# A change to a kernel

A Trainium2 kernel in Tile. Each change is traced through the code before it is run; then its result is given, and at the end why.

## The inputs

From the reference program:

~~~python
D_MODEL = 1024
BATCH = 1
SEQ = 1024
DEPTH = 1
GRID_W = 64
CTX_LEN = 256
D_MIX = D_MODEL
SSD_WIDTH = D_MIX // 2
SSD_HEADDIM = 64
SSD_HEADS = SSD_WIDTH // SSD_HEADDIM
SSD_GROUPS = 2
HEADS_PER_GROUP = SSD_HEADS // SSD_GROUPS
SSD_STATE = 128
SSD_CONV = 3
SSD_CHUNK = 128
XBC_WIDTH = SSD_WIDTH + 2 * SSD_GROUPS * SSD_STATE
FNET_WIDTH = D_MIX // 4
FNET_GROUPS = 4
FNET_GDIM = FNET_WIDTH // FNET_GROUPS
POOL_WINDOWS = (2, 4, 8, 16)
POOL_WIDTH = D_MIX // 4
POOL_GDIM = POOL_WIDTH // len(POOL_WINDOWS)
D_FF = 256 * ((8 * D_MODEL // 3 + 255) // 256)
FFN_CONV = 3
OFF_Z = 0
OFF_XBC = OFF_Z + SSD_WIDTH
OFF_DT = OFF_XBC + XBC_WIDTH
OFF_FNET = OFF_DT + 2 * SSD_HEADS
OFF_POOL = OFF_FNET + FNET_WIDTH
N_IN = OFF_POOL + POOL_WIDTH
ALPHA = (2.0 * DEPTH) ** 0.25
BETA = (8.0 * DEPTH) ** -0.25
EPS = 1e-6
kernel_name = "hybrid_ssd_fourier_pool_convffn_prefix"
~~~

The reference program's inputs, by name, type and shape:

~~~text
x: float32 [1, 1024, 1024]
c: float32 [1, 1024]
ctx: float32 [1, 256, 1024]
c_ctx: float32 [1024]
w_ada: float32 [1, 1024, 6144]
b_ada: float32 [1, 6144]
w_in: float32 [1, 1024, 2064]
ssd_conv_w: float32 [1, 3, 1024]
ssd_conv_b: float32 [1, 1024]
ssd_dt_bias: float32 [1, 2, 8]
ssd_a_log: float32 [1, 2, 8]
ssd_d: float32 [1, 8]
ssd_norm_w: float32 [1, 512]
fnet_w: float32 [1, 4, 64, 64]
pool_w: float32 [1, 4, 64, 64]
pool_scale: float32 [1, 256]
w_out: float32 [1, 1024, 1024]
ln1_g: float32 [1, 1024]
ln1_b: float32 [1, 1024]
ffn_w_up: float32 [1, 1024, 5632]
ffn_conv_w: float32 [1, 3, 3, 5632]
ffn_conv_b: float32 [1, 5632]
ffn_w_down: float32 [1, 2816, 1024]
ln2_g: float32 [1, 1024]
ln2_b: float32 [1, 1024]
~~~

## The kernel

This version passes the check below. Parts that the changes do not touch are left out, as marked.

~~~python
import math
from contextlib import ExitStack
import concourse.bass as bass
import concourse.tile as tile
from concourse import mybir
from concourse._compat import with_exitstack
F32 = mybir.dt.float32
F32R = mybir.dt.float32r
AF = mybir.ActivationFunctionType
ALU = mybir.AluOpType
PSUM = bass.MemoryType.PSUM
P = 128
D = 1024
T = 1024
NT = T // P
KD = D // P
NCTX = 256
DFF = 2816
NPAIR = DFF // P
ALPHA = 2.0 ** 0.25
EPS = 1e-6
def rev_ap(t, hi, n):
    a = t[:, hi : hi + 1]
    return bass.AP(a.tensor, a.offset, [list(a.ap[0]), [-1, n]])
@with_exitstack
# ... lines 26 to 30 left out
):
    nc = tc.nc
    V, S, G, TE = nc.vector, nc.scalar, nc.gpsimd, nc.tensor
    dbg = dbg or {}
    def dump(name, ap):
        if name in dbg:
            nc.sync.dma_start(dbg[name], ap)
    x, ctx_in = x[0], ctx_in[0]
    w_ada, b_ada, w_in, w_out = w_ada[0], b_ada, w_in[0], w_out[0]
    w_up, w_down = ffn_w_up[0], ffn_w_down[0]
    cp = ctx.enter_context(tc.tile_pool(name="cp", bufs=1))
    hp = ctx.enter_context(tc.tile_pool(name="hp", bufs=1))
    ps = ctx.enter_context(tc.tile_pool(name="ps", bufs=1, space=PSUM))
    sm = ctx.enter_context(tc.tile_pool(name="sm", bufs=2))
    qp = ctx.enter_context(tc.tile_pool(name="qp", bufs=1))
    slx = ExitStack()
    sl = slx.enter_context(tc.tile_pool(name="sl", bufs=1))
    def psa(name):
        return ps.tile([P, 1024], F32, tag="A", name=name, bufs=3)
    def psb(name):
        return ps.tile([P, 512], F32, tag="B", name=name, bufs=2)
    def qt(tag, name, shape=(P, 1024), dt=F32):
        return qp.tile(list(shape), dt, tag=tag, name=name)
    rings = {"raw": ("wr0", "wr1"), "W": ("W0", "W1"), "EM": ("EM0", "EM1"), "wp": ("w0", "w1")}
    turn = {}
    def ring(key, name, shape=(P, 1024), dt=F32):
        i = turn[key] = turn.get(key, -1) + 1
        return qt(rings[key][i % len(rings[key])], name, shape, dt)
    def half(tag, name, shape=(P, 512), dt=F32):
        return sl.tile(list(shape), dt, tag=tag, name=name, bufs=2)
    mat = cp.tile([P, 4, P], F32, name="mat")
    nc.sync.dma_start(mat, k_mat)
    ident, tri_f, tri_b, ones = mat[:, 0, :], mat[:, 1, :], mat[:, 2, :], mat[:, 3, :]
    prow = qt("q15", "prow", [P, P])
    V.memset(prow, 0.0)
    r0 = 0
    for src in (c, c_ctx, ssd_conv_w, ssd_conv_b, ssd_norm_w, pool_scale, b_ada[:, 0:2048]):
        v = src
        while len(v.shape) > 1 and v.shape[0] == 1:
            v = v[0]
        v = v.rearrange("t (r q) -> (t r) q", q=P) if len(v.shape) == 2 else v.rearrange("(r q) -> r q", q=P)
        n = v.shape[0]
        nc.sync.dma_start(prow[r0 : r0 + n, :], v)
        r0 += n
    tp = psb("prow_t")
    TE.transpose(tp[:, :P], prow, ident)
    col = cp.tile([P, 70], F32, name="col")
    V.tensor_copy(col, tp[:, :70])
    V.tensor_scalar(col[:, 62:70], col[:, 62:70], 1.0, None, op0=ALU.add)
    sil = cp.tile([P, KD, 32], F32, tag="sil", name="sil")
# ... lines 81 to 83 left out
    def cw(tap, tl):
        return col[:, 16 + tap * 8 + tl : 17 + tap * 8 + tl]
    def cb(tl):
        return col[:, 40 + tl : 41 + tl]
    def htile(tag, name):
        return hp.tile([P, KD, 512], F32R, tag=tag, name=name)
    def newton(r, v, n, name):
        t = sm.tile([P, n], F32, tag=f"rt{n}", name=f"{name}_t")
        V.tensor_tensor(t, r, r, op=ALU.mult)
        V.tensor_tensor(t, t, v, op=ALU.mult)
        V.tensor_scalar(t, t, -0.5, 1.5, op0=ALU.mult, op1=ALU.add)
        q = sm.tile([P, n], F32, tag=f"rq{n}", name=f"{name}_q")
        V.tensor_tensor(q, r, t, op=ALU.mult)
        return q
    def rstd(var, n, name, scale=1.0):
        v = sm.tile([P, n], F32, tag=f"rv{n}", name=f"{name}_v")
        V.tensor_scalar(v, var, scale, EPS, op0=ALU.mult, op1=ALU.add)
        s = sm.tile([P, n], F32, tag=f"rs{n}", name=f"{name}_s")
        S.activation(s, v, AF.Sqrt)
        r = sm.tile([P, n], F32, tag=f"rr{n}", name=f"{name}_r")
        V.reciprocal(r, s)
        return newton(r, v, n, name)
    def ln_stats(srcs, name):
        n = len(srcs)
        mv = sm.tile([P, n, 2], F32, tag=f"bmv{n}", name=f"{name}_mv")
        for i, src in enumerate(srcs):
            st = sm.tile([P, 2, 6], F32, tag="bst", name=f"{name}_st{i}")
            for j in range(2):
                V.bn_stats(st[:, j, :], src[:, j * 512 : (j + 1) * 512])
            V.bn_aggr(mv[:, i, :], st)
        r = rstd(mv[:, :, 1], n, name)
        nmr = sm.tile([P, n], F32, tag=f"nmr{n}", name=f"{name}_nmr")
        V.scalar_tensor_tensor(nmr, mv[:, :, 0], -1.0, r, op0=ALU.mult, op1=ALU.mult)
        return mv[:, :, 0], r, nmr
    def mod_transpose(xns, c0, name):
        n = len(xns)
        w, kk = n * P, 8 // n
        pt = psa(name)
        for k in range(kk):
            for i, xn in enumerate(xns):
                TE.transpose(pt[:, k * w + i * P : k * w + i * P + P], xn[:, (c0 + k) * P : (c0 + k + 1) * P], ident)
        return pt
    def mod_split(pt, n, c0, sc, sh, hi, lo, tmps, lo_eng):
        w, kk = n * P, 8 // n
        per = 512 // w
        for h in range(2):
            k0 = c0 + h * per
            tmp = tmps()
            a = hi(k0, k0 + per)
            for k in range(per):
                src = pt[:, (h * per + k) * w : (h * per + k + 1) * w]
                S.activation(a[:, k, :], src, AF.Identity, bias=sh(k0 + k), scale=sc(k0 + k))
                V.tensor_scalar(tmp[:, k * w : k * w + w], src, sc(k0 + k), sh(k0 + k), op0=ALU.mult, op1=ALU.add)
            lo_eng().tensor_tensor(lo(k0, k0 + per), tmp[:, 0:512].rearrange("p (k n) -> p k n", n=w), a.bitcast(F32),
                                   op=ALU.subtract)
    def cycle(*items):
        st = [-1]
        def nxt():
            st[0] += 1
            return items[st[0] % len(items)]
        return nxt
    def split(raw, hi, lo, eng=None):
        S.activation(hi, raw, AF.Identity)
        (eng or G).tensor_tensor(lo, raw, hi.bitcast(F32), op=ALU.subtract)
    ZW = 264
    def wraw(name):
        return ring("raw", name, [P, 4, ZW])
    wtags = cycle(("wh0", "wl0"), ("wh1", "wl1"))
    def wblock(c0, name, tags=None):
        raw = wraw(f"{name}_r")
        rv = raw[:].rearrange("p a b -> p (a b)")[:, 0:1024].rearrange("p (k n) -> p k n", n=P)
        nc.sync.dma_start(rv, w_in[:, c0 : c0 + P].rearrange("(k p) n -> p k n", p=P))
        th, tl = tags or wtags()
        wh, wl = qt(th, f"{name}_h", [P, KD, P], F32R), qt(tl, f"{name}_l", [P, KD, P], F32R)
        split(rv, wh[:], wl[:])
        return wh, wl
    def zload(j, q):
        raw = wraw(f"zb{j}{q}_r")
        rows = w_in[q * 512 : (q + 1) * 512, :].rearrange("(k p) n -> p k n", p=P)
        if j == 0:
            nc.sync.dma_start(raw[:, :, 0:16], rows[:, :, 1536:1552])
            nc.sync.dma_start(raw[:, :, 16:ZW], rows[:, :, 0:248])
        else:
            nc.sync.dma_start(raw, rows[:, :, 248:512])
        return raw
    def zsplit(j, q, raw, tags):
        wh, wl = qt(tags[0], f"zb{j}{q}_h", [P, 4, ZW], F32R), qt(tags[1], f"zb{j}{q}_l", [P, 4, ZW], F32R)
        split(raw[:], wh[:], wl[:])
        return wh, wl
    xr = {}
    def load_x(t):
        xr[t] = qt(f"q{t}", f"xr{t}")
        nc.sync.dma_start(xr[t], x[t * P : (t + 1) * P, :])
    wa = {}
    watag = cycle(*(f"q{i}" for i in range(8, 14)))
    def load_wa(hf, kk):
        wa[hf, kk] = qt(watag(), f"wa{hf}{kk}", [P, 2, 512])
        src = w_ada[kk * P : (kk + 1) * P, 0:2048].rearrange("p (s n) -> p s n", s=2)
        nc.sync.dma_start(wa[hf, kk], src[:, :, hf * 512 : hf * 512 + 512])
    zb = {}
    for t in range(4):
        load_x(t)
    zr = [zload(0, q) for q in range(2)]
    for kk in range(KD):
        load_wa(0, kk)
    for q in range(2):
        zb[0, q] = zsplit(0, q, zr[q], wtags())
    for kk in range(KD):
        load_wa(1, kk)
    for t in range(4, 8):
        load_x(t)
    zr = [zload(1, q) for q in range(2)]
    for q in range(2):
        zb[1, q] = zsplit(1, q, zr[q], (f"X{2 * q}", f"X{2 * q + 1}"))
    ctxr = [qt(f"q{14 + a}", f"ctxr{a}") for a in range(2)]
    for a in range(2):
        nc.sync.dma_start(ctxr[a], ctx_in[a * P : (a + 1) * P, :])
    hh = [htile("H0", "hh0"), htile("H1", "hh1")]
    hl = [htile("H2", "hl0"), htile("H3", "hl1")]
    ada1 = sl.tile([P, 2, 8, 2], F32, name="ada1")
    def ada_half(hf):
        pm = psb(f"pm{hf}")
        for kk in range(KD):
            for s in range(2):
                TE.matmul(pm[32 * s : 32 * s + 32, :], sil[:, kk, :], wa[hf, kk][:, s, :], start=kk == 0,
                          stop=kk == KD - 1)
        arow = half("xw", f"arow{hf}")
        V.tensor_copy(arow[0:64, :], pm[0:64, :])
        pcol = psb(f"pcol{hf}")
        for q in range(4):
            TE.transpose(pcol[:, q * 64 : q * 64 + 64], arow[0:64, q * P : q * P + P], ident[0:64, 0:64])
        f = slice(hf * 4, hf * 4 + 4)
        pcv = pcol[:, 0:256].rearrange("p (q s j) -> p s q j", s=2, j=32)
        bias = col[:, 54:70].rearrange("p (s f) -> p s f", s=2)[:, :, f]
        V.tensor_tensor(ada1[:, :, f, :], pcv[:, :, :, 0:2], bias.unsqueeze(3).broadcast_to([P, 2, 4, 2]), op=ALU.add)
    tmps = cycle(lambda: half("xw", "ht"), lambda: half("bc", "ht"))
    def latents(gi, c0s):
        for c0 in c0s:
            pt = mod_transpose([xr[4 * gi + i] for i in range(4)], c0, f"h{gi}_{c0}")
            mod_split(pt, 4, c0, lambda k: ada1[:, 1, k, 0:1], lambda k: ada1[:, 0, k, 0:1],
                      lambda a, b: hh[gi][:, a:b, :], lambda a, b: hl[gi][:, a:b, :], lambda: tmps()(),
                      cycle(G, V, G))
    def norm(dst, src, mu, r, nmr, i, eng):
        if eng is S:
            S.activation(dst, src, AF.Identity, bias=nmr[:, i : i + 1], scale=r[:, i : i + 1])
        else:
            eng.tensor_scalar(dst, src, mu[:, i : i + 1], r[:, i : i + 1], op0=ALU.subtract, op1=ALU.mult)
    st = ln_stats([xr[t] for t in range(4)], "ln1_0")
    for i in range(4):
        norm(xr[i], xr[i], *st, i, V)
    def d3(name):
        return sl.tile([P, 10, 16], F32, name=name)
    dtr = sl.tile([P, 10, 16], F32, tag="dtr", name="dtr")
    zs = nc.dram_tensor("z_scratch", [T, 512], F32, kind="Internal").ap()
    def dt_perm(ap):
        return ap.rearrange("p (d g h) -> p d g h", d=2, g=2)
    def dt_out(tl):
        return dtr[:, tl, :].rearrange("p (g d h) -> p d g h", d=2, g=2)
    def zmm(pt, j, t, k, first, last):
        wh, wl = zb[j, k // 4]
        ah = hh[t // 4][:, k, (t % 4) * P : (t % 4 + 1) * P]
        al = hl[t // 4][:, k, (t % 4) * P : (t % 4 + 1) * P]
        for i, (a, b) in enumerate(((ah, wh), (ah, wl), (al, wh))):
            TE.matmul(pt[:, j * 512 : j * 512 + ZW], a, b[:, k % 4, :], start=first and i == 0, stop=last and i == 2)
    def z_out(t, pt):
        V.tensor_copy(dt_out(t), dt_perm(pt[:, 0:16]))
        zst = ring("EM", f"zst{t}", [P, 512])
        S.activation(zst[:, 0:248], pt[:, 16:ZW], AF.Silu)
        S.activation(zst[:, 248:512], pt[:, 512 : 512 + ZW], AF.Silu)
        nc.sync.dma_start(zs[t * P : (t + 1) * P, :], zst)
    ada_half(0)
    latents(0, (0, 2))
    ada_half(1)
    latents(0, (4, 6))
    st = ln_stats([xr[t] for t in range(4, 8)], "ln1_1")
    for i in range(4):
        norm(xr[4 + i], xr[4 + i], *st, i, S if i % 2 else V)
    for t in range(4):
        pt = psa(f"pz{t}")
        for j in range(2):
            for k in range(KD):
                zmm(pt, j, t, k, k == 0, k == KD - 1)
        z_out(t, pt)
    latents(1, (0, 2, 4, 6))
    hch = [qt(f"q{8 + i}", f"hch{i}", [P, 4, NCTX], F32R) for i in range(2)]
    hcl = [qt(f"q{10 + i}", f"hcl{i}", [P, 4, NCTX], F32R) for i in range(2)]
    st = ln_stats([ctxr[0], ctxr[1]], "ln1_2")
    for i in range(2):
        norm(ctxr[i], ctxr[i], *st, i, S if i % 2 else V)
    adar = nc.dram_tensor("ada_scratch", [32, P], F32, kind="Internal").ap()
    aacc = {}
    ptags = [("W0", "W1", "q1", "q2", "q3")[i % 5] for i in range(10)]
    ptags += [("W0", "W1", "X0", "X1", "X2", "X3")[i % 6] for i in range(22)]
    def ada_piece(i):
        j, kk, q = i // 16, (i % 16) // 2, i % 2
        o = 2048 + j * 2048 + q * 1024
        if i % 16 < 2:
# ... lines 281 to 283 left out
        t = qt(ptags[i], f"wad{i}")
        nc.sync.dma_start(t, w_ada[kk * P : (kk + 1) * P, o : o + 1024])
        av = aacc[j, q][:]
        if i % 2:
            S.activation(t, t, AF.Identity, scale=sil[:, kk, 0:1])
            G.tensor_tensor(av, av, t, op=ALU.add)
        else:
            V.scalar_tensor_tensor(av, t, sil[:, kk, 0:1], av, op0=ALU.mult, op1=ALU.add)
    def ada_rows(j):
        pt = psb(f"pada{j}")
        arw = half("xw", f"arw{j}")
        for b in range(4):
            TE.matmul(pt[32 * b : 32 * b + 32, :], ones[:, 0:32], aacc[j, b // 2][:, (b % 2) * 512 : (b % 2) * 512 + 512],
                      start=True, stop=True)
        S.copy(arw, pt)
        for b in range(4):
            nc.sync.dma_start(adar[j * 16 + b * 4 : j * 16 + b * 4 + 4, :].rearrange("(o a) b -> o (a b)", o=1),
                              arw[32 * b : 32 * b + 1, :])
    npiece = [0]
    def pieces(n):
        for _ in range(n):
            if npiece[0] < 32:
                ada_piece(npiece[0])
                npiece[0] += 1
    for t in range(4, 8):
        pt = psa(f"pz{t}")
        for j in range(2):
            for k in range(KD):
                zmm(pt, j, t, k, k == 0, k == KD - 1)
        z_out(t, pt)
        pieces(2)
    wnext = wblock(512 + 4 * P, "wx4", ("q12", "q13"))
    for c0 in (0, 4):
        pt = mod_transpose(ctxr, c0, f"hc_{c0}")
        mod_split(pt, 2, c0, lambda k: ada1[:, 1, k, 1:2], lambda k: ada1[:, 0, k, 1:2],
                  lambda a, b: hch[a // 4][:, a % 4 : a % 4 + b - a, :], lambda a, b: hcl[a // 4][:, a % 4 : a % 4 + b - a, :],
                  lambda: tmps()(), cycle(G, V))
    def proj_feat(w, pt, mids=()):
        mids = list(mids)
        wh, wl = w
        for k in range(KD):
            for i, (a, b) in enumerate(((wh, hh), (wh, hl), (wl, hh))):
                for q in range(2):
                    TE.matmul(pt[:, q * 512 : q * 512 + 512], a[:, k, :], b[q][:, k, :],
                              start=k == 0 and i == 0, stop=k == KD - 1 and i == 2)
            if k % 2 == 1 and mids:
                for f in mids.pop(0):
                    f()
    def proj_ctx(whk, wlk, pt):
        i = 0
        for k in range(KD):
            ch_, cl_ = hch[k // 4][:, k % 4, :], hcl[k // 4][:, k % 4, :]
            for a, b in ((whk(k), ch_), (whk(k), cl_), (wlk(k), ch_)):
                TE.matmul(pt[:, 0:NCTX], a, b, start=i == 0, stop=i == 23)
                i += 1
    def dt_ctx():
        pt = psb("pdtc")
        proj_ctx(lambda k: zb[0, k // 4][0][:, k % 4, 0:P], lambda k: zb[0, k // 4][1][:, k % 4, 0:P], pt)
        dct = half("xw", "dct", [P, NCTX])
        V.tensor_copy(dct[0:16, :], pt[0:16, 0:NCTX])
        return dct
    par = sl.tile([P, 40], F32, name="par")
    nc.sync.dma_start(par[:, 0:16], ssd_dt_bias[0].rearrange("d h -> (d h)").partition_broadcast(P))
    nc.sync.dma_start(par[:, 16:32], ssd_a_log[0].rearrange("d h -> (d h)").partition_broadcast(P))
    nc.sync.dma_start(par[:, 32:40], ssd_d[0].partition_broadcast(P))
    dcol = par[:, 32:40]
    pe = sl.tile([P, 2, 17], F32, name="pe")
    nc.sync.dma_start(pe, k_pool)
    parp = sl.tile([P, 32], F32, name="parp")
# ... lines 353 to 355 left out
    def b10(ap):
        return ap.unsqueeze(1).broadcast_to([P, 10, 16])
    dtv, etot, ecs, ncs = (d3(n) for n in ("dtv", "etot", "ecs", "ncs"))
    nea = sl.tile([P, 16], F32, name="nea")
    wdec = sl.tile([P, 10, 16], F32, name="wdec")
    scr = nc.dram_tensor("cs_scratch", [P, P], F32, kind="Internal").ap()
    dts = {}
    def dsel(ap, d):
        return ap.rearrange("p (t d h) -> p t d h", d=2, h=4)[:, :, d, :]
    def dv(t, tl, d):
        return t[:, tl, :].rearrange("p (g d h) -> p g d h", g=2, d=2)[:, :, d, :]
    def decay_a(dct):
        for j in range(2):
            pt = psb(f"pdct{j}")
            TE.transpose(pt[:, 0:16], dct[0:16, j * P : (j + 1) * P], ident[0:16, 0:16])
            V.tensor_copy(dt_out(8 + j), dt_perm(pt[:, 0:16]))
        dtmp = qt("q15", "dtmp", [P, 6, 10, 16])
        dt1, dt2, dt3, dA, cs, tot = (dtmp[:, i] for i in range(6))
        V.tensor_tensor(dtr, dtr, b10(parp[:, 0:16]), op=ALU.add)
        V.tensor_scalar(dt1, dtr, -1.0, None, op0=ALU.mult)
        V.tensor_tensor(dt1, dt1, dtr, op=ALU.min)
        S.activation(dt1, dt1, AF.Exp)
        S.activation(nea, parp[:, 16:32], AF.Exp)
        V.tensor_scalar(dt2, dt1, 2.0, None, op0=ALU.add)
        V.reciprocal(dt3, dt2)
        V.tensor_tensor(dt1, dt1, dt3, op=ALU.mult)
        V.tensor_tensor(dt2, dt1, dt1, op=ALU.mult)
# ... lines 383 to 385 left out
        V.scalar_tensor_tensor(dt3, dt3, 1.0, dt1, op0=ALU.add, op1=ALU.mult)
        V.tensor_scalar(dtr, dtr, 0.0, None, op0=ALU.max)
        V.scalar_tensor_tensor(dtv, dt3, 2.0, dtr, op0=ALU.mult, op1=ALU.add)
# ... lines 389 to 391 left out
    def decay_b():
        dAf = dts["dA"].rearrange("p t n -> p (t n)")
        cs, tot = dts["cs"], dts["tot"]
        pt = psb("pcs")
        TE.matmul(pt[:, 0:160], tri_f, dAf, start=True, stop=True)
        TE.matmul(pt[:, 160:320], tri_b, dAf, start=True, stop=True)
# ... lines 398 to 405 left out
        V.tensor_tensor(wdec, tot, cs, op=ALU.subtract)
        S.activation(wdec, wdec, AF.Exp)
        V.tensor_tensor(wdec, wdec, dtv, op=ALU.mult)
        V.tensor_tensor(dv(wdec, 8, 0), dv(wdec, 8, 0), dv(etot, 9, 0), op=ALU.mult)
        V.tensor_tensor(dv(wdec, 9, 1), dv(wdec, 9, 1), dv(etot, 8, 1), op=ALU.mult)
    def decay_c():
        csf = dts["cs"].rearrange("p t n -> p (t n)")
        pt = psb("pcsT")
        TE.transpose(pt[:, 0:P], csf[:, 0:128], ident)
        csT = half("xw", "csT", [P, P])
        V.tensor_copy(csT, pt[:, 0:P])
        nc.sync.dma_start(scr, csT)
    blocks = [("B", 4), ("C", 6), ("B", 5), ("C", 7), ("x", 0), ("x", 1), ("x", 2), ("x", 3)]
    bT, cT, btok, xtok = [None] * 2, [None] * 2, [None] * 2, [None] * 4
    btc = sl.tile([P, 2, 256], F32, name="btc")
    xtc = [None]
    def xch(ch):
        return xtok[ch // 2][:, ch % 2, :]
    def conv1d(pt, n, tl, acc):
        S.activation(acc[:, 0:n], pt[:, 0:n], AF.Identity, bias=cb(tl), scale=cw(1, tl))
        V.scalar_tensor_tensor(acc[:, 1:n], pt[:, 0 : n - 1], cw(0, tl), acc[:, 1:n], op0=ALU.mult, op1=ALU.add)
        V.scalar_tensor_tensor(acc[:, 0 : n - 1], pt[:, 1:n], cw(2, tl), acc[:, 0 : n - 1], op0=ALU.mult, op1=ALU.add)
        S.activation(acc[:, 0:n], acc[:, 0:n], AF.Silu)
    def block_a(bi, w, mids):
        kind, tl = blocks[bi]
        pt = psa(f"px{tl}")
        proj_feat(w, pt, mids)
        if kind == "B":
            dst = bT[tl - 4] = qt(f"q{tl - 4}", f"bT{tl}")
        elif kind == "C":
            dst = cT[tl - 6] = qt(f"q{tl - 4}", f"cT{tl}")
        else:
            dst = qt(f"q{6 + tl % 2}", f"cv{tl}")
        acc = None
# ... lines 440 to 469 left out
    ms = nc.dram_tensor("m_scratch", [NT, P, 1024], F32, kind="Internal").ap()
    def chunk_pre(ch, g):
# ... lines 472 to 475 left out
        E, U = eu[:, 0], eu[:, 1]
        gt = sl.tile([P, 2, P], F32, tag="gt", name=f"gt{ch}{g}")
# ... lines 478 to 493 left out
        G.tensor_tensor(U, U, E, op=ALU.mult)
# ... lines 495 to 497 left out
    def pre(n):
        return [lambda a=pres.pop(0): chunk_pre(*a) for _ in range(min(n, len(pres)))]
    dct = [None]
    def dtc():
        dct[0] = dt_ctx()
# ... lines 503 to 516 left out
    ss = nc.dram_tensor("s_scratch", [NT, P, 2, 512], F32, kind="Internal").ap()
    def xweight(eng, src, tl, d, name):
        xw = half("xw", name, [P, 2, 256])
        eng.tensor_tensor(xw[:].rearrange("p g (h q) -> p g h q", q=64),
                          src.rearrange("p (g h q) -> p g h q", g=2, q=64),
                          dv(wdec, tl, d).unsqueeze(3).broadcast_to([P, 2, 4, 64]), op=ALU.mult)
        return xw
    stag = [cycle("q6", "q7"), cycle("q12", "q13")]
    state = [None, None]
    def init_state(d):
        pt = psb(f"pinit{d}")
        xw = [xweight(V if j else G, xtc[0][:, j, :], 8 + j, d, f"xwc{d}{j}") for j in range(2)]
        for g in range(2):
            for j in range(2):
                TE.matmul(pt[:, g * 256 : g * 256 + 256], btc[:, j, g * P : g * P + P], xw[j][:, g, :],
                          start=j == 0, stop=j == 1)
        state[d] = qt(stag[d](), f"st{d}_0", [P, 2, 256])
        S.copy(state[d], pt[:].rearrange("p (g n) -> p g n", g=2))
        nc.sync.dma_start(ss[7 * d][:, d, :], state[d][:].rearrange("p g n -> p (g n)"))
# ... lines 536 to 538 left out
        pt = psb(f"pst{d}_{ch}")
        for g in range(2):
            TE.matmul(pt[:, g * 256 : g * 256 + 256], btok[g][:, ch, :], xw[:, g, :], start=True, stop=True)
        dst, src = qt(stag[d](), f"st{d}_{n + 1}", [P, 2, 256]), state[d]
# ... lines 543 to 548 left out
    def steps(n):
        return [lambda: state_step(n, 0), lambda: state_step(n, 1)]
    PQW = [None]
    def four_weights():
        pq = qt("q15", "PQW", [P, 768])
        G.memset(pq, 0.0)
        PQ = pq[:, 0:512].rearrange("p (j q n) -> p j q n", j=2, q=2)
# ... lines 556 to 560 left out
        pt = psb("pPQ")
# ... lines 562 to 565 left out
        for j in range(2):
            for g in range(2):
                r = slice(g * 64, g * 64 + 64)
                V.tensor_copy(PQ[r, j, :, r], pt[r, j * 128 : j * 128 + 128].rearrange("p (q d) -> p q d", q=2))
        for gi in range(4):
            r = slice((gi % 2) * 64, (gi % 2) * 64 + 64)
            nc.sync.dma_start(pw[r, gi // 2, r], pool_w[0, gi])
        PQW[0] = (PQ, pw)
    def four_fold(j, f, tag):
# ... lines 575 to 583 left out
        ex = sm.tile([P, 4], F32, tag="fex", name=f"fex{j}")
# ... lines 585 to 589 left out
    def four_chan(j, feo, ex):
        PQ = PQW[0][0]
        ftt = qt("q6", f"ft{j}")
        ft = ftt[:].rearrange("p (n q d) -> p n q d", q=2, d=P)
        for h in range(2):
            pt = psb(f"pft{j}{h}")
            for n in range(2):
                for q in range(2):
# ... lines 598 to 600 left out
            S.copy(ftt[:, h * 512 : h * 512 + 512], pt)
        pt = psb(f"pex{j}")
        TE.matmul(pt[:, 0:2], PQ[:, j, 0, :], ex[:, 0:2], start=True, stop=True)
        yx = sm.tile([P, 3], F32, tag="fyx", name=f"fyx{j}")
# ... lines 605 to 607 left out
    def four_dft(j, y):
        ft, yx = fts[j]
        py = psa(f"py{j}")
        for nt in range(4):
            tab = ring("W", f"dft{j}{nt}", [P, 2, 512])
            nc.sync.dma_start(tab, k_dft[:, nt])
            for q in range(2):
# ... lines 615 to 617 left out
        def strided(ap, first, step, n):
            a = ap[:, first : first + 1]
            return bass.AP(a.tensor, a.offset, [list(a.ap[0]), [step, n]])
        for par_ in range(2):
            sc = yx[:, 0:1] if par_ == 0 else yx[:, 2:3]
            V.scalar_tensor_tensor(strided(y, par_, 2, 256), strided(py, par_, 2, 256), sc, strided(yo, par_, 2, 256),
                                   op0=ALU.add, op1=ALU.add)
            n = 255 if par_ == 0 else 256
            k1 = 510 if par_ == 0 else 511
            V.scalar_tensor_tensor(strided(y, 1024 - k1, 2, n), strided(py, k1, -2, n), sc, strided(yo, k1, -2, n),
                                   op0=ALU.add, op1=ALU.subtract)
        V.tensor_copy(y[:, 512:513], yx[:, 1:2])
    W = T + 32
    def proj_p(j, w, mids):
        pt = psa(f"pp{j}")
        proj_feat(w, pt, mids)
        t = qt(f"q{8 + j}", f"pT{j}", [P, W])
        G.memset(t[:, 0:16], 0.0)
        G.memset(t[:, T + 16 : W], 0.0)
        S.copy(t[:, 16 : T + 16], pt)
        return t
    def pool_sums(j, p):
        def wt(name):
            return ring("W", f"{name}_{j}", [P, W])
        s2, s4 = wt("s2"), wt("s4")
        V.tensor_tensor(s2[:, 1:W], p[:, 1:W], p[:, 0 : W - 1], op=ALU.add)
        up = slice(64, P)
        if j == 0:
            V.tensor_tensor(s4[up, 2 : W - 1], s2[up, 3:W], s2[up, 1 : W - 2], op=ALU.add)
            sums = (s2, s4)
        else:
            V.tensor_tensor(s4[:, 2 : W - 1], s2[:, 3:W], s2[:, 1 : W - 2], op=ALU.add)
            s8 = wt("s8")
# ... lines 651 to 662 left out
    def pool_mix(j, p):
        pw = PQW[0][1]
        pt = psa(f"ppool{j}")
        for q in range(2):
            TE.matmul(pt[:, q * 512 : q * 512 + 512], pw[:, j, :], p[:, 16 + q * 512 : 528 + q * 512], start=True,
                      stop=True)
        S.activation(p[:, 0:T], pt, AF.Identity, scale=col[:, 52 + j : 53 + j])
    zzt = cycle(*(["bc"]))
    yT = [None] * 4
    ytag = {2: "q0", 3: "q12", 1: "q13", 0: "q7"}
    lastc = [None]
    loads = {}
    def chunk_load(ch):
        M = ring("EM", f"M{ch}", [P, 8, P])
        nc.sync.dma_start(M[:].rearrange("p a b -> p (a b)"), ms[ch])
        st = ring("S", f"S{ch}", [P, 2, 512])
        nc.sync.dma_start(st, ss[ch])
        zz = half("bc", f"z{ch}")
        nc.sync.dma_start(zz, zs[ch * P : (ch + 1) * P, :])
        loads[ch] = M, st, zz
    rings["S"] = ("q10", "q11")
    rings["t1"] = ("q4", "q5")
    def chunk_y(ch):
        l = slice(ch * P, ch * P + P)
        xt = xch(ch)
        M, st, zz = loads[ch]
        y = half("xw", f"y{ch}")
        G.tensor_tensor(y[:].rearrange("p (h q) -> p h q", q=64), xt.rearrange("p (h q) -> p h q", q=64),
                        dcol.unsqueeze(2).broadcast_to([P, 8, 64]), op=ALU.mult)
        po = psa(f"po{ch}")
        for g in range(2):
            for d in range(2):
                TE.matmul(po[:, (g * 2 + d) * 256 : (g * 2 + d) * 256 + 256], cT[g][:, l],
                          st[:, d, g * 256 : g * 256 + 256], start=True, stop=True)
        pd = psb(f"pd{ch}")
        for i in range(8):
            TE.matmul(pd[:, i * 64 : i * 64 + 64], M[:, i, :], xt[:, i * 64 : i * 64 + 64], start=True, stop=True)
        t1 = ring("t1", f"t1_{ch}", [P, 2, 2, 256])
        V.tensor_tensor(t1[:].rearrange("p g d (h q) -> p (g d h) q", q=64), po[:].rearrange("p (a q) -> p a q", q=64),
                        ecs[:, ch, :].unsqueeze(2).broadcast_to([P, 16, 64]), op=ALU.mult)
        yv = y[:].rearrange("p (g n) -> p g n", g=2)
        V.tensor_tensor(y, y, pd, op=ALU.add)
        for d in range(2):
            G.tensor_tensor(yv, yv, t1[:, :, d, :], op=ALU.add)
        V.tensor_tensor(y, y, zz, op=ALU.mult)
        ssq = sm.tile([P, 2], F32, tag="ss", name=f"ss{ch}")
        for g in range(2):
            S.activation(zz[:, g * 256 : g * 256 + 256], y[:, g * 256 : g * 256 + 256], AF.Square,
                         accum_out=ssq[:, g : g + 1])
        v = sm.tile([P, 2], F32, tag="sv", name=f"sv{ch}")
        V.tensor_scalar(v, ssq, 1.0 / 256.0, EPS, op0=ALU.mult, op1=ALU.add)
        r = sm.tile([P, 2], F32, tag="sr", name=f"sr{ch}")
        S.activation(r, v, AF.Ln)
        S.activation(r, r, AF.Exp, scale=-0.5)
        r = newton(r, v, 2, f"ssn{ch}")
        V.tensor_tensor(yv, yv, r.unsqueeze(2).broadcast_to([P, 2, 256]), op=ALU.mult)
        return ch, y
    def chunk_out(ch, y):
        py = psb(f"pyt{ch}")
        for k in range(4):
            TE.transpose(py[:, k * P : k * P + P], y[:, k * P : k * P + P], ident)
        if yT[ch // 2] is None:
            yT[ch // 2] = qt(ytag[ch // 2], f"yT{ch // 2}", [P, 4, 256])
        V.tensor_tensor(yT[ch // 2][:, :, (ch % 2) * P : (ch % 2) * P + P], py[:].rearrange("p (k n) -> p k n", n=P),
                        col[:, 48:52].unsqueeze(2).broadcast_to([P, 4, P]), op=ALU.mult)
    def Y(i):
        def f():
            if i < NT:
                cur = chunk_y(order[i])
            if i > 0:
                chunk_out(*lastc[0])
            if i < NT:
                lastc[0] = cur
            if i + 2 < NT:
                chunk_load(order[i + 2])
        return f
# ... lines 739 to 741 left out
    w, wnext = wnext, wblock(1552 + P, "wf1")
    pf = psa("pf0")
    proj_feat(w, pf, [rest[0:1], [lambda: block_b(*prev)], [lambda: init_state(0)], [lambda: init_state(1)] + rest[1:2]])
    f0 = four_fold(0, pf, "q14")
    w, wnext = wnext, wblock(1808, "wp0")
    pf = psa("pf1")
    proj_feat(w, pf, [steps(0) + rest[2:3], steps(1), steps(2) + rest[3:], steps(3)])
    chunk_load(order[0])
    f1 = four_fold(1, pf, "q1")
    w, wnext = wnext, wblock(1808 + P, "wp1")
    p0 = proj_p(0, w, [steps(4), steps(5), steps(6) + [four_weights], [Y(0)]])
    chunk_load(order[1])
    four_chan(0, *f0)
    pool_sums(0, p0)
    p1 = proj_p(1, wnext, [[Y(1)], [lambda: four_dft(0, f0[0])], [Y(2)], []])
    four_chan(1, *f1)
    Y(3)()
    pool_sums(1, p1)
    four_dft(1, f1[0])
    Y(4)()
    pool_mix(0, p0)
    Y(5)()
    Y(6)()
    pool_mix(1, p1)
    Y(7)()
    Y(8)()
    wotag = [("wh0", "wl0"), ("wh1", "wl1"), ("X2", "X3"), ("q6", "q15"), ("q4", "q5"), ("X0", "X1"), ("q10", "q11"),
             ("q2", "q3")]
    KO = (4, 0, 1, 2, 3, 6, 5, 7)
    rings["wraw"] = ("wr0", "wr1", "W0", "W1")
    wo = {}
    for i, k in enumerate(KO):
        raw = ring("wraw", f"wor{k}")
        nc.sync.dma_start(raw, w_out[k * P : (k + 1) * P, :])
        wo[k] = qt(wotag[i][0], f"woh{k}", dt=F32R), qt(wotag[i][1], f"wol{k}", dt=F32R)
        split(raw[:], wo[k][0][:], wo[k][1][:], V if i % 2 else G)
    yh, yl = [None, None], [None, None]
    leng = cycle(G, V)
    for q in (1, 0):
        yh[q], yl[q] = htile(f"H{q}", f"yh{q}"), htile(f"H{2 + q}", f"yl{q}")
        for pr in (2 * q, 2 * q + 1):
            s = slice((pr % 2) * 256, (pr % 2) * 256 + 256)
            split(yT[pr][:], yh[q][:, 0:4, s], yl[q][:, 0:4, s], leng())
        for i, yy in enumerate((f0[0], f1[0], p0, p1)):
            split(yy[:, q * 512 : q * 512 + 512], yh[q][:, 4 + i, :], yl[q][:, 4 + i, :], leng())
    for j in range(2):
        dump(f"yh{j}", yh[j][:].bitcast(F32)); dump(f"yl{j}", yl[j][:].bitcast(F32))
    slx.close()
    post = ctx.enter_context(tc.tile_pool(name="post", bufs=1, reuse_waits="tile"))
    g1b = qt("EM0", "g1b")
    nc.sync.dma_start(g1b, adar[0:8, :].rearrange("a b -> (a b)").partition_broadcast(P))
    lng = qt("EM1", "ln1g")
    nc.sync.dma_start(lng, ln1_g[0].partition_broadcast(P))
    lnb = post.tile([P, D], F32, tag="p1", name="ln1b")
    nc.sync.dma_start(lnb, ln1_b[0].partition_broadcast(P))
    a2r = post.tile([16, P], F32, tag="p2", name="a2r")
    nc.sync.dma_start(a2r, adar[8:24, :])
    xatag = ("q7", "q13", "q9", "q8", "q1", "q14", "q12", "q0")
    xa = [None] * NT
    xnc = cycle(lambda n: qt("W0", n), lambda n: qt("W1", n), lambda n: post.tile([P, D], F32, tag="p0", name=n))
    def out_mm(pt, t, k, first, last):
        q = t // 4
        a = yh[q][:, k, (t % 4) * P : (t % 4 + 1) * P]
        b = yl[q][:, k, (t % 4) * P : (t % 4 + 1) * P]
        for i, (u, v) in enumerate(((a, wo[k][0]), (a, wo[k][1]), (b, wo[k][0]))):
            for nb in range(2):
                TE.matmul(pt[:, nb * 512 : nb * 512 + 512], u, v[:, nb * 512 : nb * 512 + 512],
                          start=first and i == 0, stop=last and i == 2)
    def out_tiles(ts):
        for t in ts:
            xa[t] = qt(xatag[t], f"xa{t}")
            nc.sync.dma_start(xa[t], x[t * P : (t + 1) * P, :])
        pts = [psa(f"pout{t}") for t in ts]
        for i, k in enumerate(KO):
            for t, pt in zip(ts, pts):
                out_mm(pt, t, k, i == 0, i == KD - 1)
        for t, pt in zip(ts, pts):
            z = xnc()(f"z{t}")
            V.tensor_tensor(z, pt, g1b, op=ALU.mult)
            V.scalar_tensor_tensor(xa[t], xa[t], ALPHA, z, op0=ALU.mult, op1=ALU.add)
    def post1(ts):
        st = ln_stats([xa[t] for t in ts], f"pn1_{ts[0]}")
        for i, t in enumerate(ts):
            norm(xa[t], xa[t], *st, i, S)
            G.tensor_tensor(xa[t], xa[t], lng, op=ALU.mult)
            (G if i == 0 else V).tensor_tensor(xa[t], xa[t], lnb, op=ALU.add)
        st = ln_stats([xa[t] for t in ts], f"ln2_{ts[0]}")
        xns = []
        for i, t in enumerate(ts):
            xn = xnc()(f"xn{t}")
            norm(xn, xa[t], *st, i, S)
            xns.append(xn)
        return xns
    h2h, h2l = [None, None], [None, None]
    rings["ht2"] = ("wr0", "wr1")
    def post2(ts, xns):
        q = ts[0] // 4
        if h2h[q] is None:
            h2h[q], h2l[q] = htile(f"H{q}", f"h2h{q}"), htile(f"H{2 + q}", f"h2l{q}")
        o = (min(ts) % 4) * P
        xs = [xn for _, xn in sorted(zip(ts, xns), key=lambda a: a[0])]
        for c0 in (0, 4):
            pt = mod_transpose(xs, c0, f"h2_{ts[0]}_{c0}")
            mod_split(pt, 2, c0, lambda k: ada2[:, 8 + k : 9 + k], lambda k: ada2[:, k : k + 1],
                      lambda a, b: h2h[q][:, a:b, o : o + 2 * P], lambda a, b: h2l[q][:, a:b, o : o + 2 * P],
                      lambda: ring("ht2", "h2t"), lambda: G)
    out_tiles((7, 6, 5))
    n76 = post1((7, 6))
    pt = psb("pa2")
    TE.transpose(pt[:, 0:16], a2r, ident[0:16, 0:16])
    ada2 = cp.tile([P, 16], F32, name="ada2")
    V.tensor_copy(ada2[:, 0:8], pt[:, 0:8])
    V.tensor_scalar(ada2[:, 8:16], pt[:, 8:16], 1.0, None, op0=ALU.add)
    out_tiles((4,))
    n54 = post1((5, 4))
    out_tiles((3,))
    post2((7, 6), n76)
    out_tiles((2,))
    n32 = post1((3, 2))
    post2((5, 4), n54)
    out_tiles((1, 0))
    n10 = post1((1, 0))
    post2((3, 2), n32)
    NCT = 2 * NPAIR
    chan = [(n // 2) + (n % 2) * NPAIR for n in range(NCT)]
    utags = cycle(("wh0", "wl0"), ("wh1", "wl1"))
    def up_weights(n):
        ct = chan[n]
        raw = ring("ht2", f"wur{ct}", [P, KD, P])
        nc.sync.dma_start(raw, w_up[:, ct * P : (ct + 1) * P].rearrange("(k p) n -> p k n", p=P))
        th, tl = utags()
        wh, wl = qt(th, f"wuh{ct}", [P, KD, P], F32R), qt(tl, f"wul{ct}", [P, KD, P], F32R)
        split(raw[:], wh[:], wl[:])
        return wh, wl
    cvtag = cycle("p0", "p1", "p2")
    def cvt(name, shape=(P, T)):
        return post.tile(list(shape), F32, tag=cvtag(), name=name)
    ffc = cp.tile([P, 440], F32, tag="sil", name="ffc")
    ffr = post.tile([110, 4, P], F32, tag="p2", name="ffr")
# ... lines 881 to 885 left out
    g2b = post.tile([P, D], F32, tag="p3", name="g2b")
    nc.sync.dma_start(g2b, adar[24:32, :].rearrange("a b -> (a b)").partition_broadcast(P))
    taps = [(dy, dx) for dy in (-1, 0, 1) for dx in (-1, 0, 1) if (dy, dx) != (0, 0)]
    units = []
    seen = set()
    def down_unit(u):
        group, t, nb = u
        pt = psb(f"pdn{group[0][0]}_{t}_{nb}")
        n = 3 * len(group)
        i = 0
        s = slice(nb * 512, nb * 512 + 512)
        for _, gh, gl, wh, wl in group:
# ... lines 898 to 901 left out
        if (t, nb) in seen:
            V.tensor_tensor(xa[t][:, s], xa[t][:, s], pt, op=ALU.add)
        else:
            V.scalar_tensor_tensor(xa[t][:, s], xa[t][:, s], ALPHA, pt, op0=ALU.mult, op1=ALU.add)
            seen.add((t, nb))
    def conv2d(pt, ct, parts=1):
# ... lines 908 to 911 left out
        for h in range(parts):
# ... lines 913 to 915 left out
            for dy, dx in taps:
                w = (dy + 1) * 3 + dx + 1
                r0, r1 = max(a, -dy), min(b, 16 - max(0, dy))
                c0, c1 = max(0, -dx), 64 - max(0, dx)
                dst = av[:, r0:r1, c0:c1]
                V.scalar_tensor_tensor(dst, pv[:, r0 + dy : r1 + dy, c0 + dx : c1 + dx],
                                       ffc[:, w * 44 + ct : w * 44 + ct + 1], dst, op0=ALU.mult, op1=ALU.add)
        return acc
    gtags = [("X0", "X1", "X2", "X3"), ("q2", "q3", "q4", "q5"), ("q6", "q10", "q11", "q15"), ("EM0", "EM1", "W0", "W1")]
    def up_half(pt, w, q):
        for k in range(KD):
            for j, (a, b) in enumerate(((w[0], h2h), (w[0], h2l), (w[1], h2h))):
                TE.matmul(pt[:, q * 512 : q * 512 + 512], a[:, k, :], b[q][:, k, :],
                          start=k == 0 and j == 0, stop=k == KD - 1 and j == 2)
    wu = {0: up_weights(0), 1: up_weights(1)}
    first = [psa("pu_0"), psa("pu_1")]
    for n in range(2):
        up_half(first[n], wu[n], 1)
    pt = psb("pffc")
    for j in range(4):
        TE.transpose(pt[:, j * 110 : j * 110 + 110], ffr[:, j, :], ident[0:110, 0:110])
    V.tensor_copy(ffc, pt[:, 0:440])
    post2((1, 0), n10)
    for q in range(2):
        dump(f"h2h{q}", h2h[q][:].bitcast(F32)); dump(f"h2l{q}", h2l[q][:].bitcast(F32))
    HOLD = NCT - 4
    group, queue, acc_v = [], [], None
    for n in range(NCT):
# ... lines 944 to 947 left out
        if n < 2:
            pt = first[n]
            up_half(pt, w, 0)
        else:
            pt = psa(f"pu{ct}")
            for k in range(KD):
                for j, (a, b) in enumerate(((w[0], h2h), (w[0], h2l), (w[1], h2h))):
                    for q in range(2):
                        TE.matmul(pt[:, q * 512 : q * 512 + 512], a[:, k, :], b[q][:, k, :],
                                  start=k == 0 and j == 0, stop=k == KD - 1 and j == 2)
                if k % 2 == 1 and units and n < HOLD + 0:
                    down_unit(units.pop(0))
        parts = 2 if n == NCT - 1 else 1
        acc = conv2d(pt, ct, parts)
        units.extend(queue)
# ... lines 963 to 968 left out
        for h in range(parts):
# ... lines 970 to 972 left out
            split(acc[:, s], gh[:, s], gl[:, s])
        raw = ring("ht2", f"wdr{i}")
        nc.sync.dma_start(raw, w_down[i * P : (i + 1) * P, :])
        G.tensor_tensor(raw, raw, g2b, op=ALU.mult)
# ... lines 977 to 987 left out
    for u in queue:
        down_unit(u)
        _, t, nb = u
# ... lines 991 to 995 left out
        else:
            sc = cvt(f"lnsc{t}")
            acc2 = sm.tile([P, 2], F32, tag="lnacc", name=f"lnacc{t}")
            S.activation(sc, z, AF.Identity, accum_out=acc2[:, 0:1])
            nmu = sm.tile([P, 1], F32, tag="nmu", name=f"nmu{t}")
# ... lines 1001 to 1003 left out
            nmr = sm.tile([P, 1], F32, tag="nmr1", name=f"nmr{t}")
            V.tensor_tensor(nmr, nmu, r, op=ALU.mult)
        S.activation(z, z, AF.Identity, bias=nmr, scale=r)
        G.tensor_tensor(z, z, lng, op=ALU.mult)
# ... lines 1008 to 1038 left out
_INS = ["x", "c", "ctx", "c_ctx", "w_ada", "b_ada", "w_in", "ssd_conv_w", "ssd_conv_b", "ssd_dt_bias", "ssd_a_log",
        "ssd_d", "ssd_norm_w", "fnet_w", "pool_w", "pool_scale", "w_out", "ln1_g", "ln1_b", "ffn_w_up", "ffn_conv_w",
        "ffn_conv_b", "ffn_w_down", "ln2_g", "ln2_b"]
_CONSTS = ["k_mat", "k_dft", "k_c64", "k_pool"]
_OUTS = [((1, T, D), "float32")]
def kernel(**inputs):
# ... lines 1045 to 1052 left out
    for name in _INS + _CONSTS:
        a = _np.ascontiguousarray(cst[name] if name in cst else inputs[name])
        arrays[f"in_{name}_dram"] = a
        args.append(nc.dram_tensor(f"in_{name}_dram", a.shape, _mybir.dt.from_np(a.dtype), kind="ExternalInput").ap())
    for i, (shape, dtype) in enumerate(_OUTS):
        dt = _mybir.dt.from_np(_np.dtype(dtype))
        args.append(nc.dram_tensor(f"out_{i}_dram", shape, dt, kind="ExternalOutput").ap())
# ... lines 1060 to 1065 left out
~~~

## The check

Each version is built for the chip and then run in the instruction-level simulator with its race detector on. The run must end, and the outputs must be finite and agree with the reference within bounds. A version can fail by a data race, a semaphore race, a deadlock, NaN or inf, wrong values, a read of memory that it has not written, or a refusal by the build. The simulator fills memory that was never written with NaN and refuses most reads of bytes that still belong to an earlier tile. Tile gives a tile its slot at its first write; tiles of one tag take their slots in the order in which the code first writes them, while other ready work may be reordered; a deadlock over slots is found when the kernel is built. The race detector takes semaphore waits and drains, with what follows from them, as order. Queue order serves between TensorE's matmuls and transposes, except in the row-tile case below; on another engine it does not order a compute instruction's write after an earlier compute instruction's read, whatever the distance. It also counts as data races, when nothing orders them, two engines on one PSUM bank and 32-partition quadrant, reads included; two matmuls from different row tiles of one tiling mode into one bank and quadrant; and two Pool instructions in which different Q7 cores both read or both write the same 16 partitions, the cores being counted from each operand's start partition. A wait on an engine's compute instruction covers its earlier compute instructions. Most reads of SBUF or PSUM bytes last written under another tensor's name are refused, padding included.

## Change 1, to the kernel above

~~~diff
--- before.py
+++ after.py
@@ -46,9 +46,9 @@
     slx = ExitStack()
     sl = slx.enter_context(tc.tile_pool(name="sl", bufs=1))
     def psa(name):
-        return ps.tile([P, 1024], F32, tag="A", name=name, bufs=3)
+        return ps.tile([P, 1024], F32, tag="A", name=name, bufs=2)
     def psb(name):
-        return ps.tile([P, 512], F32, tag="B", name=name, bufs=2)
+        return ps.tile([P, 512], F32, tag="B", name=name, bufs=4)
     def qt(tag, name, shape=(P, 1024), dt=F32):
         return qp.tile(list(shape), dt, tag=tag, name=name)
     rings = {"raw": ("wr0", "wr1"), "W": ("W0", "W1"), "EM": ("EM0", "EM1"), "wp": ("w0", "w1")}
@@ -845,14 +845,14 @@
             mod_split(pt, 2, c0, lambda k: ada2[:, 8 + k : 9 + k], lambda k: ada2[:, k : k + 1],
                       lambda a, b: h2h[q][:, a:b, o : o + 2 * P], lambda a, b: h2l[q][:, a:b, o : o + 2 * P],
                       lambda: ring("ht2", "h2t"), lambda: G)
-    out_tiles((7, 6, 5))
+    out_tiles((7, 6))
     n76 = post1((7, 6))
     pt = psb("pa2")
     TE.transpose(pt[:, 0:16], a2r, ident[0:16, 0:16])
     ada2 = cp.tile([P, 16], F32, name="ada2")
     V.tensor_copy(ada2[:, 0:8], pt[:, 0:8])
     V.tensor_scalar(ada2[:, 8:16], pt[:, 8:16], 1.0, None, op0=ALU.add)
-    out_tiles((4,))
+    out_tiles((5, 4))
     n54 = post1((5, 4))
     out_tiles((3,))
     post2((7, 6), n76)
~~~

### Trace

1. The hunks, in order.
 - `psa`: tag "A" goes from `bufs=3` to `bufs=2`. Each tile is [128,1024] F32, 4 KiB per partition, two banks.
 - `psb`: tag "B" goes from `bufs=2` to `bufs=4`, one bank each.
 - `out_tiles((7, 6, 5))` becomes `out_tiles((7, 6))`: two "A" tiles, `xa[7]`, `xa[6]`, and two `xnc()` tiles.
 - `out_tiles((4,))` becomes `out_tiles((5, 4))`, after `n76 = post1((7, 6))`. This changes the order of draws from the `xnc` cycle W0, W1, p0.

2. PSUM space. Before: 3×2 + 2×1 = 8 banks. After: 2×2 + 4×1 = 8 banks. The PSUM page of the Trainium skill gives 8 banks of 2 KiB per partition, so the total fits exactly and the build has room.

3. Early "A" uses: can two slots serve them? In `latents` and `mod_transpose`, each pt is drained by `mod_split` without waiting for a later "A" tile. `proj_p(0, ...)` holds pp0 while Y(0) takes its po tile: two slots. `proj_p(1, ...)` holds pp1 while the po tile of Y(1), py0 and the po tile of Y(2) pass in turn through the other slot; the po tile of Y(1) is drained by the `t1` multiply, and py0 by the visible `strided` operations. Parts of block_a, block_b, chunk_pre and four_dft are left out, so nothing is concluded from their hidden lines. No blockage shows here.

4. The `xnc` draws, by hand. `out_tiles((7, 6))`: z7 W0, z6 W1. `post1((7, 6))`: xn7 p0, xn6 W0. `out_tiles((5, 4))`: z5 W1, z4 p0. `post1((5, 4))`: xn5 W0, xn4 W1. `out_tiles((3,))`: z3 p0. Only then does the code reach `post2((7, 6), n76)`, which reads xn7 and xn6.
 Each of these tags has one slot (`bufs=1` in both `qp` and `post`). So z4 cannot be written until xn7 is released, and xn7's last readers are the transposes of `post2((7, 6), n76)`.

5. Can those transposes run ahead of z4? Other ready work may be reordered, so the code order alone does not forbid it. They write `pt = mod_transpose(xs, c0, ...)`, a fresh "A" tile h2_7_0. The first writes on tag "A" go pout7, pout6, pout5, pout4, pout3, h2_7_0.
 pout7 and pout6 drain into z7 and z6. pout5 and pout4 then take the two slots. pout5 drains through z5 in W1, whose former tile z6 is finished after its `scalar_tensor_tensor`, and pout3 gets that slot. Now pout4 and pout3 hold both.
 pout4 drains only through `V.tensor_tensor(z, pt, g1b, op=ALU.mult)` with z = z4 in p0, and that waits for xn7. pout3 drains only through z3, also p0, behind z4. h2_7_0 needs one of those two slots. The cycle is: h2_7_0 waits for pout4 or pout3; both wait for p0; p0 waits for xn7's release; that release waits for h2_7_0's transposes. No queue choice opens it.

6. Did the old order have the same cycle? There the draws were z7 W0, z6 W1, z5 p0, xn7 W0, xn6 W1, z4 p0, xn5 W0, xn4 W1, z3 p0. z4 followed z5 and z3 followed z4, all short-lived. So every pout tile drained and h2_7_0 obtained a slot, releasing W0 and W1 for xn5 and xn4. The changed grouping is what places xn7 under z4.

7. A second place: `first = [psa("pu_0"), psa("pu_1")]`. `up_half(first[n], wu[n], 1)` writes both, so both "A" slots are taken. `post2((1, 0), n10)` then needs an "A" tile for h2_1_0. pu_0 is finished by `up_half(pt, w, 0)` and then read in `conv2d`. That `up_half` reads `b[0][:, k, :]`, all 512 columns of `h2h[0]`, of which columns 0 to 255 come from `post2((1, 0))` (q = 0, o = 0).
 So h2_1_0 waits for pu_0 or pu_1, and both wait for h2_1_0. With three slots the third served it; with two this is a cycle as well, independent of step 5.

8. Tag "B" with four slots only loosens its waits. No operand changes engine, and `xa[5]` is loaded in `out_tiles` before `post1((5, 4))` reads it, so values and initialisation raise nothing.

9. Forecast. Two slot cycles follow from printed lines, each on every schedule. The first met is z4 against xn7 with pout4 and pout3 holding both "A" slots; the pu_0/pu_1 cycle stands behind it. The build should report a deadlock over slots before any value is computed.

Verdict before the run: it deadlocks (chance of passing: 2 in 100).

### Result

The version deadlocked.

~~~text
DeadlockException: Deadlock detected!
Tile z4_3605 (needed by I-3606, InstTensorTensor from kernel.py::820) is waiting for a slot of tag 'p0' of pool 'post' (bufs=1); all of that tag's slots are held by xn7_3491.
Tile h2_7_0_3720 (needed by I-3721, InstMatmult from kernel.py::124) is waiting for a slot of tag 'A' of pool 'ps' (bufs=2); all of that tag's slots are held by pout3_3666, pout4_3505.
If the tiles on a line above must be live at the same time, raise bufs= for their tag or give some of them another tag.
  line 1060, in kernel: with _tile.TileContext(nc) as tc:
~~~

## Trying a fix

Step 5 found this fault: z4 waits for p0, held by xn7, while h2_7_0 waits for an "A" slot, both held by pout3 and pout4. A repair must keep z tiles off live xn tiles. Step 7's pu_0/pu_1 cycle gets its own cure here: one "A" slot left free for h2_1_0.

~~~diff
--- before.py
+++ after.py
@@ -799,5 +799,5 @@
     xatag = ("q7", "q13", "q9", "q8", "q1", "q14", "q12", "q0")
     xa = [None] * NT
-    xnc = cycle(lambda n: qt("W0", n), lambda n: qt("W1", n), lambda n: post.tile([P, D], F32, tag="p0", name=n))
+    xnc = cycle(lambda n: qt("W0", n), lambda n: qt("W1", n))
     def out_mm(pt, t, k, first, last):
         q = t // 4
@@ -817,5 +817,5 @@
                 out_mm(pt, t, k, i == 0, i == KD - 1)
         for t, pt in zip(ts, pts):
-            z = xnc()(f"z{t}")
+            z = post.tile([P, D], F32, tag="p0", name=f"z{t}")
             V.tensor_tensor(z, pt, g1b, op=ALU.mult)
             V.scalar_tensor_tensor(xa[t], xa[t], ALPHA, z, op0=ALU.mult, op1=ALU.add)
@@ -929,7 +929,6 @@
                           start=k == 0 and j == 0, stop=k == KD - 1 and j == 2)
     wu = {0: up_weights(0), 1: up_weights(1)}
-    first = [psa("pu_0"), psa("pu_1")]
-    for n in range(2):
-        up_half(first[n], wu[n], 1)
+    first = [psa("pu_0")]
+    up_half(first[0], wu[0], 1)
     pt = psb("pffc")
     for j in range(4):
@@ -946,5 +945,5 @@
             wu[n + 1] = up_weights(n + 1)
         w = wu.pop(n)
-        if n < 2:
+        if n < 1:
             pt = first[n]
             up_half(pt, w, 0)
~~~

Every z now passes through p0 and ends at its own scalar_tensor_tensor, so each pout drains; xn pairs alternate over W0 and W1, each released by a post2 that can get an "A" slot. pu_0 holds one slot while h2_1_0 and h2_1_4 use the other, and n = 1 takes the full matmul loop. PSUM stays at 8 banks and no tag is added. The left-out lines of the final loop are the remaining risk. Chance of passing: 90 in 100.

The patched version passed the check.

The pass confirms that the build finds no slot deadlock and that the values hold in the simulator; the patched version was not run on a chip. It cures both cycles for the check, though no run tested either hunk alone. "A repair must keep z tiles off live xn tiles" is too strong: by the slot rule, an "A" slot left free for h2_7_0 would also open the first cycle, and so would h2 transposes split into one-bank tiles on tag "B". The two-bank h2 tile as printed does not fit a one-bank "B" slot. Both slot counts and the grouping stay. Given up are the z rotation over three buffers and pu_1's matmuls ahead of `post2((1, 0), n10)`.

## Why change 1 failed

The rule, from the check's text, is that a tag's tiles take slots in the code's order of first writes. A tile whose drain waits for a later tile of its own tag therefore needs a spare slot.

Before the change two things protected the `z` lines: the third "A" slot, and a grouping that kept every xn off p0 until z3 had passed. The third slot also served h2_1_0 behind pu_0 and pu_1.

On a chip. The build stops while the instructions are being ordered, so no program exists and nothing reaches a chip.

The trace in hindsight. The forecast of a deadlock was right. Steps 4 and 5 decided it: the draw order recounts to xn7 third and z4 sixth, both p0. Step 3 leaves the left-out helper lines open; as tiles of one tag are first written in code order, pout4 and pout3 holding the "A" slots shows that every earlier "A" tile was served with two slots. Step 7's second cycle, h2_1_0 behind pu_0 and pu_1, follows from the printed code, but no run reported it, since the report names the earlier one. The patched version does not have it: only pu_0 is taken before `post2((1, 0), n10)`, and h2_1_0 uses the other slot.

To carry over. When a change lowers a tag's slots or regroups calls that draw from a shared tag cycle, write out the draws again. Check whether a tile's drain waits, through data or through another tag's slot, for a later tile of its own tag, and whether a slot is left for that later tile.
